# Four-layer block: windowed attention, two gated FFNs, state-space layer, RMS norms

A Trainium2 kernel in Tile, and a series of changes to it. Each change is traced through the code, then its result is given.

Activations are kept feature-major as eight planes of 128 partitions and processed in token blocks of 384, 384 and 320. Each projection runs as three TensorE matmuls on high and low parts, with weights streamed through the `big` tag in the order of `wsrc`. `rstd` squares the eight planes into a two-plane tile `acc`, sums over partitions with a matmul against `ones` (1/D), refines the reciprocal root on VectorE and transposes it back into PSUM as `pr`. `post_norm` scales `y` by `pr` and adds the residual loaded into `xl`; `pre_norm` copies `pr` into `rb` and returns `hh`, `hl` and `r`. All semaphores come from tracked tile dependencies, and each pool tag has a fixed number of slots handed out at first write.

## The inputs

The reference program's inputs, by name, type and shape:

~~~text
x_prompt: float32 [1, 1024, 1024]
x_sample: float32 [1, 64, 1024]
cache_k: float32 [1, 1, 128, 4, 64]
cache_v: float32 [1, 1, 128, 4, 64]
state_ssm_re: float32 [1, 1, 64, 64]
state_ssm_im: float32 [1, 1, 64, 64]
cache_conv: float32 [2, 1, 2, 5632]
g_pre_mix: float32 [2, 1024]
g_post_mix: float32 [2, 1024]
g_pre_ffn: float32 [2, 1024]
g_post_ffn: float32 [2, 1024]
w_qkv: float32 [1, 1024, 1536]
b_qkv: float32 [1, 1536]
attn_sinks: float32 [1, 16]
w_o: float32 [1, 1024, 1024]
b_o: float32 [1, 1024]
ssm_lam_re: float32 [1, 64, 64]
ssm_lam_im: float32 [1, 64, 64]
ssm_log_dt: float32 [1, 64]
ssm_b_re: float32 [1, 64, 64, 16]
ssm_b_im: float32 [1, 64, 64, 16]
ssm_c_re: float32 [1, 64, 16, 64]
ssm_c_im: float32 [1, 64, 16, 64]
ssm_d: float32 [1, 1024]
w_glu: float32 [1, 1024, 2048]
b_glu: float32 [1, 2048]
w_up: float32 [2, 1024, 5632]
conv_w: float32 [2, 3, 5632]
conv_b: float32 [2, 5632]
w_down: float32 [2, 2816, 1024]
~~~

## The kernel

This version passes the check below. Parts that the changes do not touch are left out, as marked.

~~~python
import math
from contextlib import ExitStack, contextmanager
import concourse.bass as bass
import concourse.tile as tile
from concourse import mybir
from concourse._compat import with_exitstack
F32 = mybir.dt.float32
F32R = mybir.dt.float32r
I32 = mybir.dt.int32
AF = mybir.ActivationFunctionType
ALU = mybir.AluOpType
AX = mybir.AxisListType
P = 128
D = 1024
KD = 8
SEQ, DEC, PAST = 1024, 64, 512
T = SEQ + DEC
BLK = [(0, 384), (384, 384), (768, 320)]
DFF = 2816
KF = DFF // P
MAGIC = 0x5F3759DF
AHEAD = 2
LOW = 1500
HIGH = 500
NC_ = 137
OBC, OCC, OTB = 128, 320, 576
PRM = 852
class Core:
    def __init__(self, ctx, tc, a):
        self.ctx, self.tc, self.nc, self.a = ctx, tc, tc.nc, a
        nc = self.nc
        pool = lambda n, **k: ctx.enter_context(tc.tile_pool(name=n, bufs=1, **k))
        self.ready, self.wsrc = [], [("w_qk", 8), ("w_qk", 9), ("w_v", 0), ("w_v", 1)] + [("w_qk", m) for m in range(KD)]
        self.wsrc += [("w_o", m) for m in range(KD)]
        for i in range(2):
            for c in range(KF // 2 + 1):
                if c < KF // 2:
                    self.wsrc += [("w_up", i, m + e) for m in (2 * c, 2 * c + 1) for e in (0, KF)]
                if c > 0:
                    self.wsrc += [("w_down", i, 2 * c - 2 + e) for e in range(2)]
            if i == 0:
                self.wsrc += [("w_glu", m + e) for m in range(KD) for e in (0, KD)]
        self.const = pool("const")
        self.wts = pool("wts")
        self.blk = pool("blk")
        self.yp = pool("yp")
        self.tmp = pool("tmp")
        self.small = pool("small")
        self.ps = pool("ps", space=bass.MemoryType.PSUM)
        self.dram = pool("dr", space=bass.MemoryType.DRAM)
        jp = self.col_minus_row()
        self.ident = self.const.tile([P, P], F32, name="ident")
        nc.vector.tensor_scalar(self.ident, jp, 0.0, None, op0=ALU.is_equal)
        self.ones = self.const.tile([P, 1], F32, name="ones")
        nc.vector.memset(self.ones, 1.0 / D)
        pp = a["pp"]
        self.pp = self.const.tile([P, pp.shape[1]], F32, name="ppt")
        nc.gpsimd.dma_start(self.pp, pp)
        self.nsnk = self.const.tile([P, 8], F32, name="nsnk")
        nc.vector.tensor_scalar(self.nsnk, self.pp[:, PPO["snk"]:PPO["snk"] + 8], -1.0, None, op0=ALU.mult)
    def col_minus_row(self):
        jp = self.t4([P, P], "jp", I32)
        self.nc.gpsimd.iota(jp, pattern=[[1, P]], base=0, channel_multiplier=-1)
        return jp
    def bt(self, pool, b, name, dt=F32):
        n = BLK[b][1]
        if b < 2:
            return pool.tile([P, KD, n], dt, name=name, tag=pool.name + "A", bufs=4 if pool is self.blk else 2)
        return pool.tile([P, KD, n], dt, name=name, tag=pool.name + "B", bufs=2 if pool is self.blk else 1)
    def t4(self, shape, name, dt=F32):
        return self.tmp.tile(shape, dt, name=name, tag="t4", bufs=5)
    def big(self, shape, name, dt=F32R):
        return self.wts.tile(shape, dt, name=name, tag="big", bufs=6)
    @contextmanager
    def later(self, n):
        p = self.tc.cur_priority
        self.tc.cur_priority = p + n
        yield
        self.tc.cur_priority = p
    @contextmanager
    def boundary(self):
        with self.tc.tile_pool(name="bd", bufs=1) as self.bd:
            yield
    def n2(self, n, name):
        return self.bd.tile([P, 2, n], F32, name=name, bufs=2)
    def pt(self, shape, name):
        return self.prep.tile(shape, F32, name=name, tag="pt", bufs=2)
    def mm_ps(self, name="mm"):
        return self.ps.tile([P, 512], F32, name=name, tag="mm", bufs=5)
    def sm_ps(self, name="sm"):
        return self.ps.tile([P, 512], F32, name=name, tag="sm", bufs=2)
    @staticmethod
    def staged(units, lag=1):
        live = []
        for u in units + [None] * 8:
            if u is not None:
                live.append(u)
            for v in list(reversed(live)):
                if next(v, StopIteration) is StopIteration:
                    live.remove(v)
    @staticmethod
    def tail_order(n, k):
        return [(m, b) for m in range(n - k) for b in range(3)] + [(m, b) for b in range(3) for m in range(n - k, n)]
    def unit(self, src):
        while len(self.wsrc) and len(self.ready) < 1 + AHEAD:
            x = self.wsrc.pop(0)
            self.ready.append((x, self.load_unit(x)))
        x, w = self.ready.pop(0)
        assert x is src or x == src, "order of use"
        return w
    def load_unit(self, src):
        nc = self.nc
        ap = self.a[src[0]]
        for i in src[1:]:
            ap = ap[i]
        raw = self.wts.tile([P, D], F32, name="raw", bufs=2)
        nc.sync.dma_start(raw, ap)
        w = self.big([P, 2, D], "whl")
        nc.scalar.activation(w[:, 0], raw, AF.Copy)
        nc.vector.tensor_sub(w[:, 1], raw, w[:, 0].bitcast(F32))
        return w
    def mm3(self, out, w, sl, xh, xl, start, stop):
        nc = self.nc
        nc.tensor.matmul(out, w[:, 0, sl], xl, start=start, stop=False)
        nc.tensor.matmul(out, w[:, 0, sl], xh, start=False, stop=False)
        nc.tensor.matmul(out, w[:, 1, sl], xh, start=False, stop=stop)
    def rstd(self, src, n, tag, extra=False, bcast=True):
        nc = self.nc
        acc = self.n2(n, tag)
        nc.scalar.activation(acc, src[:, 0:2], AF.Square)
        for q in range(1, 4):
            sq = self.n2(n, tag)
            nc.scalar.activation(sq, src[:, 2 * q:2 * q + 2], AF.Square)
            nc.vector.tensor_add(acc, acc, sq)
        p0 = self.tc.cur_priority
        self.tc.cur_priority = p0 - HIGH
        cuts = [(c, min(c + P, n)) for c in range(0, n, P)] + ([(n - P, n)] if extra else [])
        pr = self.ps.tile([P, 512], F32, name="pr", tag="sp", bufs=1) if tag == "sqa" else self.sm_ps("pr")
        st = pr[:, 384:]
        for i, (c, e) in enumerate(cuts):
            for h in range(2):
                nc.tensor.matmul(st[:e - c, i:i + 1], acc[:, h, c:e], self.ones, start=h == 0, stop=h == 1)
        nt = len(cuts)
        v = self.small.tile([P, 4, 4], F32, name="nv", bufs=2)
        x, hx, r, t = (v[:, i, :nt] for i in range(4))
        if n % P:
            nc.vector.memset(v, 1.0)
            k = n // P
            nc.vector.tensor_scalar(x[:, :k], st[:, :k], 1e-6, None, op0=ALU.add)
            nc.vector.tensor_scalar(x[:n % P, k:k + 1], st[:n % P, k:k + 1], 1e-6, None, op0=ALU.add)
            if extra:
                nc.vector.tensor_scalar(x[:, k + 1:], st[:, k + 1:nt], 1e-6, None, op0=ALU.add)
        else:
            nc.vector.tensor_scalar(x, st[:, :nt], 1e-6, None, op0=ALU.add)
        ri = r.bitcast(I32)
        nc.vector.tensor_scalar(ri, x.bitcast(I32), 1, None, op0=ALU.logical_shift_right)
        nc.vector.tensor_scalar(hx, x, -0.5, None, op0=ALU.mult)
        nc.vector.tensor_scalar(ri, ri, -1.0, float(MAGIC), op0=ALU.mult, op1=ALU.add)
        for _ in range(3):
            nc.vector.tensor_mul(t, r, r)
            nc.vector.tensor_mul(t, t, hx)
            nc.vector.scalar_tensor_tensor(r, t, 1.5, r, op0=ALU.add, op1=ALU.mult)
        for i, (c, e) in enumerate(cuts[:(n + P - 1) // P] if bcast else []):
            w = e - c
            nc.tensor.transpose(pr[:, c:e], r[:w, i:i + 1].to_broadcast([w, P]), self.ident[:w, :w])
        self.tc.cur_priority = p0
        return pr, r
    def pre_norm(self, xt, b, g, rb, extra=False):
        nc = self.nc
        t0, n = BLK[b]
        hh, hl = self.bt(self.blk, b, "hh", F32R), self.bt(self.blk, b, "hl", F32R)
        for k in range(KD):
            gk = g[:, k:k + 1]
            nc.scalar.activation(hh[:, k], xt[:, k], AF.Copy, scale=gk)
            nc.vector.scalar_tensor_tensor(hl[:, k], xt[:, k], gk, hh[:, k].bitcast(F32), op0=ALU.mult, op1=ALU.subtract)
        pr, r = self.rstd(xt, n, "sqb", extra)
        nc.scalar.activation(rb[:, t0:t0 + n], pr[:, :n], AF.Copy)
        return hh, hl, r
    def post_norm(self, y, b, g, xsrc):
        nc = self.nc
        n = BLK[b][1]
        pr, _ = self.rstd(y, n, "sqa")
        for q in range(4):
            xl = self.n2(n, "xl")
            nc.sync.dma_start(xl, xsrc[:, 2 * q:2 * q + 2])
            for k in range(2 * q, 2 * q + 2):
                nc.vector.scalar_tensor_tensor(y[:, k], y[:, k], g[:, k:k + 1], pr[:, :n], op0=ALU.mult, op1=ALU.mult)
            (nc.gpsimd if q % 2 or b < 2 else nc.vector).tensor_add(y[:, 2 * q:2 * q + 2], y[:, 2 * q:2 * q + 2], xl)
    def ffn(self, i, h, rb, after, side=None):
        nc, tc, a = self.nc, self.tc, self.a
        off = PPO
        cw = lambda j, m: self.pp[:, off["cw"] + (i * 3 + j) * 44 + m:off["cw"] + (i * 3 + j) * 44 + m + 1]
        cb = lambda m: self.pp[:, off["cb"] + i * 44 + m:off["cb"] + i * 44 + m + 1]
        y = [None] * 3
        cst = self.small.tile([P, 44, 2, 2], F32, name="cst", bufs=1)
        def up_start(m):
            w = self.unit(("w_up", i, m))
            u = self.t4([P, T + 4], "u")
            nc.vector.memset(u[:, 0:2], 0.0)
            c0 = off["cc"] + (i * 44 + m) * 2
            nc.vector.tensor_copy(u[:, SEQ + 2:SEQ + 4], self.pp[:, c0:c0 + 2])
            return w, u
        def up_block(w, u, b):
            t0, n = BLK[b]
            ps = self.mm_ps()
            for k in range(KD):
                self.mm3(ps[:, :n], w, slice(k * P, (k + 1) * P), h[b][0][:, k], h[b][1][:, k], k == 0, k == KD - 1)
            np_ = min(n, SEQ - t0)
            nc.vector.tensor_mul(u[:, t0 + 2:t0 + 2 + np_], rb[:, t0:t0 + np_], ps[:, :np_])
            if np_ < n:
                nc.vector.tensor_mul(u[:, SEQ + 4:], rb[:, SEQ:], ps[:, np_:n])
        def up_tile(m):
            if m in first:
                w, u = first.pop(m)
            else:
                w, u = up_start(m)
                for b in range(3):
                    up_block(w, u, b)
            nc.vector.tensor_copy(cst[:, m], bass.AP(tensor=u.tensor, offset=u[:, SEQ:SEQ + 2].offset,
                                                     ap=[u.ap[0], [T + 2 - SEQ, 2], [1, 2]]))
            t = self.t4([P, T + 2], "t")
            nc.scalar.activation(t, u[:, 0:T + 2], AF.Identity, bias=cb(m), scale=cw(0, m))
            nc.vector.scalar_tensor_tensor(t, u[:, 1:T + 3], cw(1, m), t, op0=ALU.mult, op1=ALU.add)
            nc.vector.scalar_tensor_tensor(t, u[:, 2:T + 4], cw(2, m), t, op0=ALU.mult, op1=ALU.add)
            return t
        def g_tile(f):
            ta = up_tile(f)
            nc.scalar.activation(ta, ta, AF.Gelu_apprx_tanh)
            tb = up_tile(KF + f)
            nc.vector.tensor_mul(ta[:, :SEQ], ta[:, :SEQ], tb[:, :SEQ])
            nc.vector.tensor_mul(ta[:, SEQ + 2:], ta[:, SEQ + 2:], tb[:, SEQ + 2:])
            gp = self.big([P, 2, T], "g")
            for s, d, n in ((0, 0, SEQ), (SEQ + 2, SEQ, DEC)):
                nc.scalar.activation(gp[:, 0, d:d + n], ta[:, s:s + n], AF.Copy)
                nc.vector.tensor_sub(gp[:, 1, d:d + n], ta[:, s:s + n], gp[:, 0, d:d + n].bitcast(F32))
            return gp
        def down(c, gs, last):
            ws = [self.unit(("w_down", i, 2 * c + k)) for k in range(2)]
            def part(b):
                t0, n = BLK[b]
                if c == 0:
                    y[b] = self.bt(self.yp, b, "y")
                for m in range(KD):
                    ps = self.mm_ps()
                    for k in range(2):
                        self.mm3(ps[:, :n], ws[k], slice(m * P, (m + 1) * P), gs[k][:, 0, t0:t0 + n], gs[k][:, 1, t0:t0 + n],
                                 k == 0, k == 1)
                    if c == 0:
                        nc.scalar.activation(y[b][:, m], ps[:, :n], AF.Copy)
                    else:
                        nc.vector.tensor_add(y[b][:, m], y[b][:, m], ps[:, :n])
                if last:
                    after(b, y[b])
            for b in range(3):
                part(b)
        first = {m: up_start(m) for m in (0, KF, 1)}
        for b in range(3):
            for w, u in first.values():
                up_block(w, u, b)
        prev = None
        for c in range(KF // 2):
            gs = []
            f_ = 2 * c
            for k in range(2):
                gs.append(g_tile(2 * c + k))
                for _ in range(1 if f_ + k < 3 else 2):
                    if side is not None:
                        with self.later(LOW):
                            next(side, None)
            if prev is not None:
                down(c - 1, prev, False)
            prev = gs
        nc.gpsimd.dma_start(a["o_conv"][i], cst.rearrange("p m s j -> p (m s j)"))
        if side is not None:
            for _ in side:
                pass
            self.hd = []
            self.pms = [self.ssm_pm(q) for q in range(6)]
        with self.boundary():
            down(KF // 2 - 1, prev, True)
    def attention(self, h, rb, after):
        nc, tc, a = self.nc, self.tc, self.a
        off = PPO
        with tc.tile_pool(name="at", bufs=1) as ap:
            kT = ap.tile([P, 2, T + P], F32, name="kT")
            vt = ap.tile([P, 10, 2 * P], F32, name="vt")
            cs = self.big([P, 2, T], "cs", F32)
            bv = self.t4([P, 2 * P], "bv")
            nc.gpsimd.dma_start(cs, a["rope"])
            nc.gpsimd.dma_start(bv, a["b_v"].to_broadcast([P, 2 * P]))
            nc.gpsimd.dma_start(kT[:, :, T:], a["cache_k"])
            nc.gpsimd.dma_start(vt[:, 9], a["cache_v"])
            swap = [i + 8 if i < 8 else i - 8 if i < 16 else i for i in range(32)]
            q = [None] * 3
            def rope_tile(m, dst):
                w = self.unit(("w_qk", m))
                for b, (t0, n) in enumerate(BLK):
                    ps = self.mm_ps()
                    for k in range(KD):
                        self.mm3(ps[:, :n], w, slice(k * P, (k + 1) * P), h[b][0][:, k], h[b][1][:, k], k == 0, k == KD - 1)
                    x = self.t4([P, 2, n], "rx")
                    bc = off["bqkv"] + m
                    nc.vector.tensor_mul(x[:, 0], rb[:, t0:t0 + n], ps[:, :n])
                    nc.scalar.activation(x[:, 0], x[:, 0], AF.Identity, bias=self.pp[:, bc:bc + 1])
                    nc.vector.stream_shuffle(x[:, 1], x[:, 0], swap)
                    nc.gpsimd.tensor_mul(x[:, 1], x[:, 1], cs[:, 1, t0:t0 + n])
                    nc.vector.tensor_mul(x[:, 0], x[:, 0], cs[:, 0, t0:t0 + n])
                    nc.vector.tensor_add(dst(b), x[:, 0], x[:, 1])
            for p in range(2):
                rope_tile(8 + p, lambda b: kT[:, p, BLK[b][0]:BLK[b][0] + BLK[b][1]])
            wv = [self.unit(("w_v", i)) for i in range(2)]
            for tt in range(9):
                b = min(tt // 3, 2)
                o = tt * P - BLK[b][0] if tt < 8 else BLK[2][1] - P
                ps = self.mm_ps()
                for k in range(KD):
                    w, s = wv[k // 4], slice((k % 4) * 256, (k % 4) * 256 + 256)
                    hh, hl = h[b][0][:, k, o:o + P], h[b][1][:, k, o:o + P]
                    nc.tensor.matmul(ps[:, :256], hl, w[:, 0, s], start=k == 0, stop=False)
                    nc.tensor.matmul(ps[:, :256], hh, w[:, 0, s], start=False, stop=False)
                    nc.tensor.matmul(ps[:, :256], hh, w[:, 1, s], start=False, stop=k == KD - 1)
                i = tt - 3 * b if tt < 8 else 3
                nc.vector.scalar_tensor_tensor(vt[:, tt], ps[:, :256], h[b][2][:, i:i + 1], bv, op0=ALU.mult, op1=ALU.add)
            for p in range(2):
                nc.gpsimd.dma_start(a["o_kp"][:, p], kT[:, p, SEQ - P:SEQ])
                nc.gpsimd.dma_start(a["o_ks"][:, p, :64], kT[:, p, T + 64:])
                nc.gpsimd.dma_start(a["o_ks"][:, p, 64:], kT[:, p, SEQ:T])
            nc.gpsimd.dma_start(a["o_vp"], vt[:, 7])
            nc.gpsimd.dma_start(a["o_vs"][:64], vt[64:, 9])
            nc.gpsimd.dma_start(a["o_vs"][64:], vt[64:, 8])
            for b in range(3):
                q[b] = self.bt(self.yp, b, "q")
            for m in range(8):
                rope_tile(m, lambda b: q[b][:, m])
            oh = [None] * 3
            def scores(c, p):
                b = min(c // 6, 2)
                t0 = c * 64 - BLK[b][0]
                odd = c == 16 or c % 2 == 1
                nk = 64 * min(c + 1, 3) if c < 16 else 192
                k0 = max(c - 2, 0) * 64 if c < 16 else SEQ
                if c == 16:
                    tiles = [8, 9]
                elif odd:
                    tiles = [(c - 3) // 2, (c - 1) // 2]
                else:
                    tiles = [(c - 2) // 2, c // 2]
                first = 1 if c < 2 else 0
                qb = self.t4([P, 4, 2, 64], "qb")
                nc.gpsimd.memset(qb[:64, :, 1], 0.0)
                nc.gpsimd.memset(qb[64:, :, 0], 0.0)
                nc.vector.tensor_copy(qb[:64, :, 0], q[b][:64, p * 4:p * 4 + 4, t0:t0 + 64])
                nc.vector.tensor_copy(qb[64:, :, 1], q[b][64:, p * 4:p * 4 + 4, t0:t0 + 64])
                bg = self.big([P, 2, D], "ptT", F32)
                pt = bg[:, 0].rearrange("q (j e k) -> q j e k", j=4, e=4)
                tT = bg[:, 1].rearrange("k (i c) -> k i c", i=2)
                if odd:
                    if c != 1:
                        nc.gpsimd.memset(pt[:, :, 0], 0.0)
                    e0 = 4 - nk // 64
                else:
                    nc.gpsimd.memset(pt[:, :, 3], 0.0)
                    e0 = 3 - nk // 64
                s4 = self.small.tile([P, 5, 4], F32, name="s4", bufs=3)
                mx, nm, sm, es, rr = (s4[:, i] for i in range(5))
                sps = []
                for jj in range(2):
                    ps = self.mm_ps("sps")[:, :2 * nk].rearrange("q (j k) -> q j k", j=2)
                    for j in range(2):
                        nc.tensor.matmul(ps[:, j], qb[:, 2 * jj + j].rearrange("d a q -> d (a q)"), kT[:, p, k0:k0 + nk],
                                         start=True, stop=True)
                    nc.vector.tensor_reduce(mx[:, 2 * jj:2 * jj + 2], ps, axis=AX.X, op=ALU.max)
                    sps.append(ps)
                snk = self.pp[:, off["snk"] + p * 4:off["snk"] + p * 4 + 4]
                nc.vector.scalar_tensor_tensor(nm, mx, -0.125, self.nsnk[:, p * 4:p * 4 + 4], op0=ALU.mult, op1=ALU.min)
                nc.vector.tensor_add(es, snk, nm)
                for j in range(4):
                    nc.scalar.activation(pt[:, j, e0:e0 + nk // 64].rearrange("q e k -> q (e k)"), sps[j // 2][:, j % 2], AF.Exp,
                                         bias=nm[:, j:j + 1], scale=0.125, accum_out=sm[:, j:j + 1])
                nc.scalar.activation(es, es, AF.Exp)
                yield
                nc.vector.tensor_add(sm, sm, es)
                nc.vector.reciprocal(rr, sm)
                pv = pt[:, :, e0:e0 + nk // 64].rearrange("q j e k -> q j (e k)")
                nc.vector.tensor_mul(pv, pv, rr[:, :, None].to_broadcast([P, 4, nk]))
                for i in range(first, 2):
                    ps = self.mm_ps("tps")
                    for j in range(4):
                        nc.tensor.transpose(ps[:, j * P:(j + 1) * P], pt[:, j, 2 * i:2 * i + 2].rearrange("q e k -> q (e k)"),
                                            self.ident)
                    if i == 0:
# ... lines 392 to 396 left out
                for e in range(2):
                    for i in range(first, 2):
                        nc.tensor.matmul(po[64 * e:64 * e + 64, :256],
                                         vt[:, tiles[i], (2 * p + e) * 64:(2 * p + e) * 64 + 64],
                                         tT[:, i].rearrange("k (j a q) -> k a j q", j=4, a=2)[:, e], start=i == first, stop=i == 1)
# ... lines 402 to 424 left out
    def ssm_setup(self):
        nc, a = self.nc, self.a
        NG = 64
        self.prm = self.dram.tile([P, NG, PRM], F32, name="prm")
        self.kd = self.dram.tile([NG * 32, 15, 16], F32, name="kd")
        self.sd = self.dram.tile([P, NG, 2, 16], F32, name="sd")
        self.cf = self.const.tile([P, 5, NG], F32, name="cf")
        self.sg = self.const.tile([P, 2], F32, name="sg")
        nc.vector.memset(self.sg[:64, 0:1], -1.0)
        nc.vector.memset(self.sg[64:, 0:1], 1.0)
        nc.vector.memset(self.sg[:64, 1:2], 1.0)
        nc.vector.memset(self.sg[64:, 1:2], -1.0)
    def ssm_small(self):
        nc, a = self.nc, self.a
        V = nc.vector
        NG = 64
        ta = self.prep.tile([P, 4, 2, 138], F32, name="tab").rearrange("p a b c -> p (a b c)")[:, :12 * NG].rearrange("p (a g) -> p a g", a=12)
        tb = self.prep.tile([P, 4, P], F32, name="t2").rearrange("p a b -> p (a b)")[:, :4 * NG].rearrange("p (a g) -> p a g", a=4)
# ... lines 443 to 447 left out
        MUL, ADD, SUB = ALU.mult, ALU.add, ALU.subtract
        def exp(out, x):
            big = 12582912.0 + 127.0
            ts(T1, x, 1.4426950408889634, MUL, big, ADD)
            ts(T2, T1, big, SUB)
            V.scalar_tensor_tensor(T3, T2, -0.693145751953125, x, op0=MUL, op1=ADD)
            V.scalar_tensor_tensor(T3, T2, -1.42860677e-6, T3, op0=MUL, op1=ADD)
            V.tensor_scalar(T1.bitcast(I32), T1.bitcast(I32), 23, None, op0=ALU.logical_shift_left)
            ts(T2, T3, 1.0 / 40320, MUL)
            for k in range(7, 0, -1):
                V.scalar_tensor_tensor(T2, T2, 1.0 / math.factorial(k), T3, op0=ADD, op1=MUL)
            V.scalar_tensor_tensor(out, T2, 1.0, T1, op0=ADD, op1=MUL)
# ... lines 460 to 528 left out
    def ssm_chunk(self, q):
        nc, a = self.nc, self.a
        G, V = nc.gpsimd, nc.vector
# ... lines 532 to 538 left out
        bc = self.prep.tile([P, 4, 160], F32, name="bc", bufs=1)
        pw = self.prep.tile([P, 4, 2, 16], F32, name="pw")
# ... lines 541 to 546 left out
        t2 = self.prep.tile([P, 4, P], F32, name="t2")
# ... lines 548 to 569 left out
        for e in range(4):
            r = slice(32 * e, 32 * e + 32)
            nc.tensor.matmul(kps[r, 0:16], bb[:, e], ca[:, e], start=True, stop=True)
            nc.tensor.matmul(kps[r, 16:P], bb[:, e], v4(pp[:, :, 0])[:, e].rearrange("p i t -> p t i")[:, 0:7], start=True, stop=True)
        kt = self.prep.tile([P, P + 16], F32, name="kt")
        dm = kt[:, P:]
# ... lines 576 to 589 left out
        for e in range(4):
            nc.tensor.transpose(wps[:, e * P:e * P + P], w[:, e], self.ident)
        b3 = self.pt([P, 4, 192], "b3")
        wv = wps.rearrange("p (g n) -> p g n", g=4)
# ... lines 594 to 596 left out
        tab = self.prep.tile([P, 4, 2, 138], F32, name="tab")
# ... lines 598 to 614 left out
    def ssm_toeplitz(self, q):
        nc = self.nc
        tl, tp = self.pt([P, 8, P], "tl"), self.pt([P, 8, P], "tp")
        kd = self.kd
        for s in range(8):
            src = bass.AP(tensor=kd.tensor, offset=kd[8 * q * 32:8 * q * 32 + 1, 7 - s].offset, ap=[[240, 16], [7680, 8], [1, P]])
            dst = tl.rearrange("(j s) g f -> j s g f", s=8)[:, s]
            nc.sync.dma_start(dst, src)
        nc.scalar.activation(tp.rearrange("p g (i t) -> p g i t", i=16), tl.rearrange("p g (t i) -> p g i t", i=16), AF.Copy)
        nc.sync.dma_start(self.prm[:, 8 * q:8 * q + 8, 0:P], tp)
    def ssm_prep(self):
        self.prep_ctx = self.tc.tile_pool(name="prep", bufs=1)
# ... lines 627 to 637 left out
    def ssm_norm(self, xt, b, g):
# ... lines 639 to 642 left out
        hd = self.dram.tile([D, 8, nb], F32, name=f"hd{b}")
# ... lines 644 to 669 left out
        for i in range(nt):
            w = min(P, n - i * P)
            nc.vector.tensor_scalar(ex[:w, 16 * i:16 * i + w // 8], self.dsel[:w, :w // 8], r[:w, i:i + 1], None, op0=ALU.mult)
            nc.tensor.matmul(ps[:, 16 * i:16 * i + w // 8], self.lsel[:w], ex[:w, 16 * i:16 * i + w // 8], start=True, stop=True)
        if b < 2:
            nc.scalar.activation(self.rs[:, 48 * b:48 * b + 48], ps[:, :48], AF.Copy)
# ... lines 676 to 678 left out
    def ssm_load(self, b):
# ... lines 680 to 682 left out
        for i, ng in enumerate((22, 22, 18, 2)):
            if b == 0:
                if i < 3:
                    u = self.yp.tile([P, ng, NC_], F32, name="U", tag="ypA" if i < 2 else "ypB", bufs=2 if i < 2 else 1)
                else:
                    u = self.sp.tile([P, ng, NC_], F32, name="U3")
# ... lines 689 to 691 left out
            o += ng
            (nc.vector if b == 2 or i % 2 else nc.gpsimd).tensor_mul(u, u, self.rs[:, None, c0:c0 + nb].to_broadcast([P, ng, nb]))
    def ssm_pm(self, q):
        tag, n = (("blkA", 4) if q % 3 < 2 else ("blkB", 2)) if q < 6 else ("big", 6)
        pool = self.blk if q < 6 else self.wts
        pm = pool.tile([P, 2, PRM], F32, name="pm", tag=tag, bufs=n)
        self.nc.sync.dma_start(pm, self.prm[:, 2 * q:2 * q + 2])
        return pm
    def ssm(self, after):
        nc, tc, a = self.nc, self.tc, self.a
        off = PPO
        yd = self.dram.tile([D, 8, NC_], F32, name="yd")
        zh, zl = [None] * 3, [None] * 3
        with tc.tile_pool(name="ss", bufs=1) as sp:
# ... lines 706 to 708 left out
            U = [u[:, g] for u in self.up for g in range(u.shape[1])]
            h0 = sp.tile([P, 64], F32, name="h0")
            nc.gpsimd.dma_start(h0, a["s_h0"])
            fin = sp.tile([P, 2, 64, 2], F32, name="fin")
            ys = [None]
            def batch(q):
# ... lines 715 to 718 left out
                for e in range(2):
                    nc.tensor.matmul(v2(p1)[:, e], pm[:, e, OBC:OBC + P], U[2 * q + e], start=True, stop=True)
                    nc.tensor.matmul(v2(p2)[:, e], pm[:, e, OBC + 64:OBC + 192], U[2 * q + e], start=True, stop=True)
                wk = sp.tile([P, 2, 274], F32, name="wk", bufs=3)
                A, t = v2(wk[:, 0]), v2(wk[:, 1])
# ... lines 724 to 727 left out
                gt = sp.tile([P, 3, 2, 138], F32, name="gt", bufs=3)
# ... lines 729 to 738 left out
                for o in range(2):
                    x = gt[:, 1 + o, :, 128:138]
                    nc.gpsimd.tensor_copy(fin[:, o, 2 * q:2 * q + 2], bass.AP(tensor=x.tensor, offset=x.offset, ap=[x.ap[0], [138, 2], [9, 2]]))
                yield
                p3 = self.sm_ps("p3")
                for e in range(2):
                    nc.tensor.matmul(v2(p3)[:, e], pm[:, e, 0:P], U[2 * q + e], start=True, stop=False)
                    nc.tensor.matmul(v2(p3)[:, e], pm[:, e, OCC:OCC + P], gc[:, e, 0:NC_], start=False, stop=False)
                    nc.tensor.matmul(v2(p3)[:, e], pm[:, e, OCC + P:OCC + 2 * P], gs[:, e, 0:NC_], start=False, stop=True)
                if q % 4 == 0:
                    ys[0] = self.t4([P, 8, NC_], "ys")
# ... lines 750 to 770 left out
            ps = self.sm_ps("fps")
            nc.tensor.matmul(ps[:, :P], perm, fin[:, 1].rearrange("p g s -> p (g s)"), start=True, stop=True)
            fo = sp.tile([P, P], F32, name="fo")
            nc.vector.tensor_add(fo, fin[:, 0].rearrange("p g s -> p (g s)"), ps[:, :P])
# ... lines 775 to 795 left out
PPO = {}
def pp_layout():
    o = 0
    for n, w in (("g", 64), ("snk", 8), ("bqkv", 10), ("bo", 8), ("bglu", 16), ("cw", 2 * 3 * 44), ("cb", 88), ("cc", 176)):
        PPO[n] = o
        o += w
    return o
PPW = pp_layout()
def host_inputs(z):
# ... lines 805 to 840 left out
    cr, ci = (f(z[n])[0].transpose(2, 0, 1) for n in ("ssm_c_re", "ssm_c_im"))
    st = lambda u, v: np.concatenate([u, v], 0)
    dd = np.broadcast_to(f(z["ssm_d"]).reshape(1, 64, 16), (P, 64, 16))
    out["s_bc"] = np.ascontiguousarray(np.concatenate([st(br, bi), st(bi, br), st(cr, ci), st(ci, cr), dd], 2))
    out["s_h0"] = np.ascontiguousarray(np.concatenate([f(z["state_ssm_re"])[0, 0].T, f(z["state_ssm_im"])[0, 0].T], 0))
    out["w_glu"] = unit(f(z["w_glu"])[0])
    out["rope"] = rope.reshape(P, 2, T)
    return out
OUTS = {"o_y": (P, KD, T), "o_conv": (2, P, 176), "o_kp": (P, 2, P), "o_ks": (P, 2, P), "o_vp": (P, 256), "o_vs": (P, 256), "o_st": (P, P)}
def build(tc, a):
    nc = tc.nc
    with ExitStack() as ctx:
# ... lines 853 to 856 left out
        xd = [c.dram.tile([P, KD, T], F32, name=f"x{i}") for i in range(3)]
# ... lines 858 to 869 left out
            def f(b, y):
                c.post_norm(y, b, g(post), xs[b])
                nc.sync.dma_start(xo[b], y)
                if pre == 4:
                    c.ssm_norm(y, b, g(pre))
                elif pre is not None:
                    if b == 0:
                        rb.append(c.t4([P, T], "rb"))
                    nxt[b] = c.pre_norm(y, b, g(pre), rb[0])
# ... lines 879 to 887 left out
def kernel(**inputs):
# ... lines 889 to 893 left out
    a = {k: nc.dram_tensor("in_" + k, v.shape, F32, kind="ExternalInput").ap() for k, v in arr.items()}
    for k, s in OUTS.items():
        a[k] = nc.dram_tensor("out_" + k, s, F32, kind="ExternalOutput").ap()
    with tile.TileContext(nc, schedule_with_timeline_sim=True) as tc:
        build(tc, a)
    r = _run(nc, [{"in_" + k: v for k, v in arr.items()}], core_ids=[0]).results[0]
    y = np.ascontiguousarray(r["out_o_y"].transpose(1, 0, 2).reshape(D, T).T)
    kk = lambda n: np.ascontiguousarray(r[n].transpose(2, 1, 0)).reshape(1, 1, P, 4, 64)
    vv = lambda n: r[n].reshape(1, 1, P, 4, 64)
    st = lambda h, j: np.ascontiguousarray(r["out_o_st"].reshape(2, 64, 64, 2)[h, :, :, j].T)[None, None]
    cv = r["out_o_conv"].reshape(2, P, 44, 2, 2).transpose(3, 0, 4, 2, 1).reshape(2, 2, 1, 2, 5632)
    return (y[None, :SEQ], y[None, SEQ:], kk("out_o_kp"), vv("out_o_vp"), kk("out_o_ks"), vv("out_o_vs"),
            st(0, 0), st(1, 0), st(0, 1), st(1, 1), cv[0], cv[1])
~~~

## The check

Each version is built for the chip and then run in the instruction-level simulator with its race detector on. The run must end, and the outputs must be finite and agree with the reference within bounds. A version can fail by a data race (a PSUM bank conflict among them), a semaphore race, a deadlock, NaN or inf, wrong values, a read of memory that it has not written, or a refusal by the build. The simulator fills memory that was never written with NaN and refuses most reads of bytes that still belong to an earlier tile. Tile gives a tile its slot at its first write; tiles of one tag take their slots in the order in which the code first writes them, while other ready work may be reordered; a deadlock over slots is found when the kernel is built.

## Change 1, to the kernel above

~~~diff
--- before.py
+++ after.py
@@ -132,16 +132,16 @@
             sq = self.n2(n, tag)
             nc.scalar.activation(sq, src[:, 2 * q:2 * q + 2], AF.Square)
             nc.vector.tensor_add(acc, acc, sq)
+        nc.vector.tensor_add(acc[:, 0], acc[:, 0], acc[:, 1])
         p0 = self.tc.cur_priority
         self.tc.cur_priority = p0 - HIGH
         cuts = [(c, min(c + P, n)) for c in range(0, n, P)] + ([(n - P, n)] if extra else [])
         pr = self.ps.tile([P, 512], F32, name="pr", tag="sp", bufs=1) if tag == "sqa" else self.sm_ps("pr")
         st = pr[:, 384:]
         for i, (c, e) in enumerate(cuts):
-            for h in range(2):
-                nc.tensor.matmul(st[:e - c, i:i + 1], acc[:, h, c:e], self.ones, start=h == 0, stop=h == 1)
+            nc.tensor.matmul(st[:e - c, i:i + 1], acc[:, 0, c:e], self.ones, start=True, stop=True)
         nt = len(cuts)
-        v = self.small.tile([P, 4, 4], F32, name="nv", bufs=2)
+        v = self.small.tile([P, 4, 4], F32, name="nv" + tag, bufs=1 if tag == "sqa" else 3)
         x, hx, r, t = (v[:, i, :nt] for i in range(4))
         if n % P:
             nc.vector.memset(v, 1.0)
~~~

The change adds `acc[:, 1]` into `acc[:, 0]` before the partition sum, replaces the two accumulating matmuls per cut with one, and splits `nv` by `tag` into one `sqa` and three `sqb` buffers. Two things are to be checked: whether `acc[:, 0]` holds all eight planes' squares when the matmul reads it, and whether every `r` still to be read keeps its slot without blocking a later `nv` tile.

`src` has `KD = 8` planes. ScalarE squares planes 0 and 1 into `acc`, and for q = 1, 2, 3 VectorE adds planes 2q and 2q+1. So `acc[:, 0]` holds planes 0, 2, 4, 6 and `acc[:, 1]` holds 1, 3, 5, 7. The new add stands after those adds and before the matmuls, and all of them touch `acc`, so tracked dependencies order them. The one matmul therefore reads eight planes, each once. Each cut writes its own column `i`; the Trainium skill's PSUM page states that a later starting matmul clears the bank's written-bits but not its data, so finished columns stay.

`post_norm` takes `pr, _`, so a `sqa` `r` is last read by the transposes inside `rstd`, which need nothing from a later norm. One buffer suffices, since the next `sqa` tile waits at most for those transposes.

`pre_norm` returns `r`, and attention reads `h[b][2]` for b = 0, 1, 2. Three `sqb` buffers hold all three together, so block 2 does not wait on attention. `ffn` reads only `h[b][0]` and `h[b][1]`, and the `r` in `ssm_norm` is read there by its own `tensor_scalar`.

Verdict: it passes the check.

Result: the version passed the check.

## Change 2, on top of change 1

~~~diff
--- before.py
+++ after.py
@@ -21,7 +21,7 @@
 MAGIC = 0x5F3759DF
 AHEAD = 2
 LOW = 1500
-HIGH = 500
+HIGH = 0
 NC_ = 137
 OBC, OCC, OTB = 128, 320, 576
 PRM = 852
@@ -185,7 +185,7 @@
             nc.sync.dma_start(xl, xsrc[:, 2 * q:2 * q + 2])
             for k in range(2 * q, 2 * q + 2):
                 nc.vector.scalar_tensor_tensor(y[:, k], y[:, k], g[:, k:k + 1], pr[:, :n], op0=ALU.mult, op1=ALU.mult)
-            (nc.gpsimd if q % 2 or b < 2 else nc.vector).tensor_add(y[:, 2 * q:2 * q + 2], y[:, 2 * q:2 * q + 2], xl)
+            (nc.vector if q % 2 else nc.gpsimd).tensor_add(y[:, 2 * q:2 * q + 2], y[:, 2 * q:2 * q + 2], xl)
     def ffn(self, i, h, rb, after, side=None):
         nc, tc, a = self.nc, self.tc, self.a
         off = PPO
~~~

The change sets `HIGH` to 0, so `rstd` no longer shifts its priority, and puts the residual adds of `post_norm` on GpSimd for even `q` and VectorE for odd `q`. Two things are to be checked: whether the tiles of `sp`, `sm` and `nv` can all get slots in the resulting schedule, and whether every pair of `y` planes is complete before `xo[b]` and the next norm read it.

`HIGH` enters only `self.tc.cur_priority = p0 - HIGH`, which now assigns `p0`. Priority chooses among ready work; the order of first writes within a tag is code order. The one `sp` slot holds a `sqa` `pr` until the eight `scalar_tensor_tensor` of `post_norm`, which need `y`, `g` and `pr` but no `xl` and no later norm. In `pre_norm`, a `sqb` `pr` in `sm` is last read by the copy into `rb`. The `sqa` `nv` slot ends with the transposes in `rstd`, and three `sqb` slots cover the three `h[b][2]` that attention keeps. No tile waits on work that stands behind it.

Four values of `q` cover planes 0 to 7 in pairs for every block. For each pair VectorE scales both planes, then GpSimd (q = 0, 2) or VectorE (q = 1, 3) adds `xl` to those planes only. Both operands are in SBUF, so GpSimd's lack of PSUM access, stated in the Trainium skill's GPSIMD page, does not matter. The `xo[b]` store and the next norm read `y` after all four adds in code order, so their dependencies cover both engines.

Verdict: it passes the check.

Result: the version passed the check.

## Change 3, on top of change 1

~~~diff
--- before.py
+++ after.py
@@ -21,7 +21,7 @@
 MAGIC = 0x5F3759DF
 AHEAD = 2
 LOW = 1500
-HIGH = 500
+HIGH = 0
 NC_ = 137
 OBC, OCC, OTB = 128, 320, 576
 PRM = 852
@@ -132,7 +132,6 @@
             sq = self.n2(n, tag)
             nc.scalar.activation(sq, src[:, 2 * q:2 * q + 2], AF.Square)
             nc.vector.tensor_add(acc, acc, sq)
-        nc.vector.tensor_add(acc[:, 0], acc[:, 0], acc[:, 1])
         p0 = self.tc.cur_priority
         self.tc.cur_priority = p0 - HIGH
         cuts = [(c, min(c + P, n)) for c in range(0, n, P)] + ([(n - P, n)] if extra else [])
~~~

The change sets `HIGH` to 0 and removes the VectorE add of `acc[:, 1]` into `acc[:, 0]`, leaving the single matmul per cut. Two things are to be checked: whether the tiles of `sp`, `sm` and `nv` can all get slots under the unshifted priority, and whether `acc[:, 0]`, as the matmul reads it, represents the squares of all eight planes of `src`.

With `HIGH = 0` the line `self.tc.cur_priority = p0 - HIGH` assigns `p0`, which changes no dependency and no tag order. The one `sp` slot is released by the eight `scalar_tensor_tensor` of `post_norm`, the `pr` of `pre_norm` leaves `sm` with the copy into `rb`, the single `sqa` `nv` slot ends with the transposes, and three `sqb` slots serve the three `h[b][2]` of attention. Slots are available.

`acc` has two planes: index 0 collects squares of `src` planes 0, 2, 4, 6 and index 1 those of 1, 3, 5, 7. The remaining matmul reads `acc[:, 0, c:e]` with `start=True, stop=True`. With the add removed, no line reads `acc[:, 1]` into the sum, so 4 x 128 = 512 of the 1024 features reach `st`, while `self.ones` still holds 1.0 / D with D = 1024.

For planes of equal energy `st` is half the mean square, and `r` is about 1.414 times too large. That factor goes into `rb`, into the `vt` scaling through `h[b][2]`, and into `y` in `post_norm`. All values are written and finite, but they do not match the reference.

Verdict: it gives wrong values.

Result: the version gave wrong values.

~~~text
output 0 (1, 1024, 1024): relative error 7.969e-01 (under 2e-2 is asked for); farthest at (0, 309, 388): 10.539816856384277 for 0.9339679479598999
output 1 (1, 64, 1024): relative error 9.491e-01 (under 2e-2 is asked for); farthest at (0, 3, 420): -9.392839431762695 for 0.15620160102844238
output 2 (1, 1, 128, 4, 64): relative error 4.162e-01 (under 2e-2 is asked for); farthest at (0, 0, 11, 1, 30): -5.503462791442871 for -3.692962646484375
output 3 (1, 1, 128, 4, 64): relative error 4.159e-01 (under 2e-2 is asked for); farthest at (0, 0, 112, 0, 58): -5.584392070770264 for -3.808756113052368
output 4 (1, 1, 128, 4, 64): relative error 2.974e-01 (under 2e-2 is asked for); farthest at (0, 0, 116, 0, 42): -5.890511512756348 for -3.9556636810302734
[cut]
~~~

## Change 4, to the kernel above

~~~diff
--- before.py
+++ after.py
@@ -21,7 +21,7 @@
 MAGIC = 0x5F3759DF
 AHEAD = 2
 LOW = 1500
-HIGH = 500
+HIGH = 0
 NC_ = 137
 OBC, OCC, OTB = 128, 320, 576
 PRM = 852
@@ -185,7 +185,7 @@
             nc.sync.dma_start(xl, xsrc[:, 2 * q:2 * q + 2])
             for k in range(2 * q, 2 * q + 2):
                 nc.vector.scalar_tensor_tensor(y[:, k], y[:, k], g[:, k:k + 1], pr[:, :n], op0=ALU.mult, op1=ALU.mult)
-            (nc.gpsimd if q % 2 or b < 2 else nc.vector).tensor_add(y[:, 2 * q:2 * q + 2], y[:, 2 * q:2 * q + 2], xl)
+            (nc.vector if q % 2 else nc.gpsimd).tensor_add(y[:, 2 * q:2 * q + 2], y[:, 2 * q:2 * q + 2], xl)
     def ffn(self, i, h, rb, after, side=None):
         nc, tc, a = self.nc, self.tc, self.a
         off = PPO
~~~

The change sets `HIGH` to 0, removing the priority shift in `rstd`, and assigns the residual adds in `post_norm` by the parity of `q` alone, even to GpSimd and odd to VectorE. Two things are to be checked: whether the two shared `nv` slots and the `sp` slot are released in time for each later tile, and whether each `xl` slot is rewritten only after its add has read it.

`HIGH` = 0 leaves `cur_priority` at `p0`; it reorders ready work but not the first writes of a tag. The `sp` slot is released by eight `scalar_tensor_tensor` that need only `y`, `g` and `pr`. A `sqa` `r` ends at its transposes, and `ffn` reads no `h[b][2]`. The longest hold on `nv` is attention, which reads three `r` against two slots.

Block 2's `nv` can wait for block 0's `r`, last read at `tt` = 2. Those `vt` steps need `hh` and `hl`, written before `rstd`, and an `mm` slot. Six `rope_tile` tiles come first: m = 8 for blocks 0 and 1 reads parts of `rb` whose `nv` already has a slot, and releases, while m = 8 block 2 and the three of m = 9 behind its `rx` can wait. Four of five slots are held; the fifth serves `tt` = 0, 1, 2 in turn, and `nv` frees.

`xl` has two slots for four loads per block. The load for q = 2 waits until GpSimd's add of q = 0 or VectorE's add of q = 1 has released a slot, and that for q = 3 for the next slot released. Each add needs only its own `xl` and two scaled planes, so every slot is read, then refilled.

Verdict: it passes the check.

Result: the version passed the check.

## Change 5, on top of change 2

~~~diff
--- before.py
+++ after.py
@@ -21,7 +21,7 @@
 MAGIC = 0x5F3759DF
 AHEAD = 2
 LOW = 1500
-HIGH = 0
+HIGH = 500
 NC_ = 137
 OBC, OCC, OTB = 128, 320, 576
 PRM = 852
~~~

The change sets `HIGH` from 0 to 500, so the part of `rstd` between the saving and restoring of `cur_priority` is scheduled at a shifted priority. Two things are to be checked: whether the shifted matmuls read `acc` only after its in-place add has finished, and whether the first writes of the `sp`, `sm` and `nv` tiles can all obtain slots in the resulting order.

The add `nc.vector.tensor_add(acc[:, 0], acc[:, 0], acc[:, 1])` stands before `p0 = self.tc.cur_priority`, so it keeps the unshifted priority, while the matmuls get `p0 - 500`. They read `acc[:, 0, c:e]`, which the add writes, so there is a tracked edge from VectorE to TensorE. Priority selects among instructions whose inputs are ready and removes no edge. A lifted matmul still waits for the add, and the add for the last `sq`.

Within each tag first writes stay in code order. A lifted `sqa` matmul of the next block needs the one `sp` slot, which the eight unshifted `scalar_tensor_tensor` release; they run on VectorE from `y`, `g` and a `pr` already transposed, and need nothing from that matmul. The `pr` of `pre_norm` in `sm` is released by ScalarE's copy into `rb`. The single `sqa` `nv` slot is released by transposes that read their own `r` and `ident` and write a `pr` that already has its slot. The three `sqb` slots hold the three `r` that attention reads as `h[b][2]`. The line `self.tc.cur_priority = p0` ends the shift, and no wait closes on itself.

Verdict: it passes the check.

Result: the version passed the check.
